# A change to a kernel

A Trainium2 kernel in raw Bass. Each change is traced through the code before it is run; then its result is given, and at the end why.

## The inputs

From the reference program:

~~~python
D_MODEL = 1024
BATCH = 1
SEQ = 256
DEPTH = 2
N_EVEN = (DEPTH + 1) // 2
N_ODD = DEPTH // 2
CONV_WIDTH = 4
NORM_EPS = 1e-6
LRU_WIDTH = D_MODEL
LRU_BLOCKS = 16
LRU_BLOCK = LRU_WIDTH // LRU_BLOCKS
LRU_C = 8.0
SSD_WIDTH = D_MODEL
SSD_HEAD_DIM = 64
SSD_HEADS = SSD_WIDTH // SSD_HEAD_DIM
SSD_GROUPS = 2
SSD_STATE = 128
SSD_CHUNK = 128
SSD_CONV_CH = SSD_WIDTH + 2 * SSD_GROUPS * SSD_STATE
REC_IN = 2 * LRU_WIDTH + SSD_WIDTH + SSD_CONV_CH + SSD_HEADS
REC_OUT = LRU_WIDTH + SSD_WIDTH
ATT_HEADS = 16
ATT_HEAD_DIM = D_MODEL // ATT_HEADS
ATT_WIDTH = ATT_HEADS * ATT_HEAD_DIM
ROPE_DIM = ATT_HEAD_DIM // 4
ROPE_THETA = 500000.0
DILATED_PATTERNS = ((128, 1), (512, 4), (2048, 16))
FFN_HIDDEN = -(-8 * D_MODEL // (3 * 256)) * 256
CHUNK = 64
Q_BLOCK = 128
MLA_HEADS = 8
MLA_Q_LORA = 512
MLA_KV_LORA = 256
MLA_NOPE = 128
MLA_ROPE = 64
MLA_V = 128
MLA_WIDTH = MLA_HEADS * MLA_V
ROPE_BASE = 10000.0
RWKV_HEAD = 64
RWKV_HEADS = D_MODEL // RWKV_HEAD
GLA_HEADS = 4
def setup_inputs(seed=0):
    out = dict(first_inputs(seed))
    for name, value in second_inputs(seed + 1).items():
        if name != "x":
            out[name + "_2"] = value
    return out
def setup_inputs(seed=0):
    import zlib
    import numpy as np
    out = dict(_drawn_inputs(seed))
    spreads = {}
    factors = {'lru_b_r': 8.0,
     'lru_b_i': 8.0,
     'att_norm': 3.026,
     'att_q_norm': 5.515,
     'att_k_norm': 5.918,
     'norm_post_2': 3.047,
     'rwkv_k_a_2': 4.559,
     'rwkv_r_k_2': 4.173}
    for name, (base, spread) in spreads.items():
        noise = np.random.default_rng([zlib.crc32(name.encode()), seed]).standard_normal(out[name].shape)
        drawn = base * np.exp(spread * noise) if base else spread * noise
        out[name] = jnp.asarray(drawn.astype(out[name].dtype))
    for name, factor in factors.items():
        out[name] = (out[name] * factor).astype(out[name].dtype)
    return out
~~~

## The kernel

This version passes the check below. Parts that the changes do not touch are left out, as marked.

~~~python
from contextlib import ExitStack
import numpy as np
import concourse.bass as bass
from concourse import mybir
F32 = mybir.dt.float32
F32R = mybir.dt.float32r
I32 = mybir.dt.int32
ALU = mybir.AluOpType
ACT = mybir.ActivationFunctionType
AX = mybir.AxisListType.X
P = 128
T = 256
TT = T // P
D = 1024
DK = D // P
COLS = 256
# ... lines 17 to 19 left out
CH = 64
# ... lines 21 to 23 left out
def constants():
# ... lines 25 to 50 left out
    half = 8
# ... lines 52 to 82 left out
def vector_rows():
# ... lines 84 to 90 left out
    at, pack, row = {}, 0, 0
    for name, n in sizes + second:
        if row + n > P or name == second[0][0]:
            pack, row = pack + 1, 0
# ... lines 95 to 97 left out
VEC_AT, FIRST_PACKS, PACKS = vector_rows()
# ... lines 99 to 108 left out
        self.sem, self.counts = sem, {}
    def due(self, eng, n=1):
        k = self.counts[id(eng)] = self.counts.get(id(eng), 0) + n
        return k
class Banks:
    def __init__(self, tiles, full, free):
        self.banks, self.filled, self.emptied = list(zip(tiles, full, free)), 0, 0
    def fill(self):
        tile, full, free = self.banks[self.filled % len(self.banks)]
        self.filled += 1
        return tile, free, full.sem
    def empty(self):
        self.emptied += 1
        return self.banks[(self.emptied - 1) % len(self.banks)]
def program(nc, A, out, stop=None):
    with ExitStack() as ctx:
        def sem(name):
            return Count(ctx.enter_context(nc.semaphore(name)))
# ... lines 127 to 182 left out
        ident, ones, ones64, half, tri = (const(n) for n in ("ident", "ones", "ones64", "half", "tri"))
        cols = buf(PACKS * P)
        def col(name, i=0, n=1):
            name, _, l = name.partition("/")
            pack, row, rows = VEC_AT[name]
            at = pack * P + row + i + (int(l) * (rows // 2) if l else 0)
            return cols[:, at:at + n]
        X = buf(DK, T)
        H = buf(DK, T)
        STAT = buf(4, T)
        biases = buf(4)
# ... lines 194 to 226 left out
        CBM = spare[:, 3 * D + 2 * P:3 * D + 4 * P].rearrange("p (a b) -> p a b", a=2)
        PREV = spare[:, 3 * D + 4 * P:4 * D + 4 * P].rearrange("p (a b) -> p a b", a=2)
# ... lines 229 to 233 left out
        assert SPLIT_AT + SPLIT + 4 * T <= AR - 2 * 3 * D - (PACKS - FIRST_PACKS) * P
# ... lines 235 to 245 left out
        VT, O, SQK = buf(TT, D), buf(DK, T), buf(DK, T)
        ROT = O
        SC, PR, PT = ([buf(CAUSAL) for _ in range(n)] for n in (2, 4, 4))
        MX, SM = [buf(TT) for _ in range(2)], [buf(TT) for _ in range(4)]
        place[0] = AR - 2 * 3 * D - (PACKS - FIRST_PACKS) * P
        at_modulation = place[0]
        ADA_W, ADA_SUM, PACK2 = buf(2, 3 * D // 2), buf(2, 3 * D // 2), buf(PACKS - FIRST_PACKS, P)
        OUT_HIGHS = [rounded(UNIT, at=at_modulation + 3 * D + 15 + n * UNIT) for n in range(HIGHS)]
        place[0] = at_modulation
        ADTRI, SEG, ECS = (buf(16, P) for _ in range(3))
        assert top_of_recurrent <= AR - 2 * 3 * D - (PACKS - FIRST_PACKS) * P
# ... lines 257 to 263 left out
        M, M_LOW = in_place(DK, T)
        GT = buf(DK, T)
        XOUT = flat(M).rearrange("p (t d) -> p t d", t=TT)
# ... lines 267 to 273 left out
        QN, KN, ZM, OM, SQM = (buf(DK, T) for _ in range(5))
        ROTM = OM[:, 0:4]
        VM = buf(TT, D)
# ... lines 277 to 282 left out
        assert place[0] <= AR - 2 * 3 * D - (PACKS - FIRST_PACKS) * P
# ... lines 284 to 286 left out
        GV = buf(TT, D)
# ... lines 288 to 321 left out
        SQT, _, RST = (buf(DK, T) for _ in range(3))
# ... lines 323 to 325 left out
        BDT, KDT, VTK, KKT = ([buf(D), None] for _ in range(4))
# ... lines 327 to 330 left out
        VTK[1], KKT[1], KDT[1] = (buf(D) for _ in range(3))
# ... lines 332 to 343 left out
        taken = [sem("half_taken_a"), sem("half_taken_b")]
# ... lines 345 to 350 left out
        vbanks = Banks(psum[2:5], [sem(f"full_for_vector_{i}") for i in range(3)],
                       [sem(f"vector_emptied_{i}") for i in range(3)])
        abanks = Banks(psum[5:8], [sem(f"full_for_scalar_{i}") for i in range(3)],
                       [sem(f"scalar_emptied_{i}") for i in range(3)])
        x_landed, first_constants, later_constants = sem("x_landed"), sem("first_constants_landed"), sem("later_constants_landed")
        scale_ready, diagonal_ready = sem("token_scale_ready"), sem("diagonal_ready")
        columns_ready, inner_free, gate_done, z_done = sem("columns_ready"), sem("inner_free"), sem("gate_done"), sem("z_done")
        first_high, first_split = sem("stage_input_high"), sem("stage_input_split")
        direct_normed, direct_high, direct_split = sem("direct_normed"), sem("direct_high"), sem("direct_split")
# ... lines 360 to 366 stand in the diff
        bv_ready = sem("bv_ready")
        condition_ready = sem("condition_ready")
        conv_fronts_zeroed = sem("conv_fronts_zeroed")
        cumulated = sem("cumulated")
# ... lines 371 to 407 left out
        merge_ready = sem("merge_ready")
        merged = sem("merged")
        normed = sem("normed")
        output_ready = sem("output_ready")
        output_written = sem("output_written")
# ... lines 413 to 419 left out
        rms_ready = sem("rms_ready")
# ... lines 421 to 426 left out
        act_squares, squares_added = sem("act_squares"), sem("squares_added")
# ... lines 428 to 436 left out
        x_ready = sem("x_ready")
# ... lines 438 to 450 left out
        pe, dve, act, gp, sp = nc.tensor, nc.vector, nc.scalar, nc.gpsimd, nc.sync
# ... lines 452 to 459 left out
        def load_first_up(l):
            sp.wait_ge(unit_used.sem, last_split[l] + 1)
            for s in range(2):
                for to, frm in ffn_up[l].loads(s, WHOLE_UP[s]):
                    sp.dma_start(to, frm).then_inc(landed[s].sem, 16)
        def load_up(l):
            job, turns = ffn_up[l], turns_before[l]
            with sp.Fori(1, UPS) as j:
                for s in range(2):
                    sp.wait_ge(lo_ready[s].sem, j + turns)
                    for to, frm in job.loads(j * 2 + s, WHOLE_UP[s]):
                        sp.dma_start(to, frm).then_inc(landed[s].sem, 16)
        def load_down(l):
            job, turns = ffn_down[l], turns_before[l]
            for q in range(2):
                sp.wait_ge(lo_ready[q].sem, turns + UPS)
                for to, frm in job.loads(q, WHOLE_DOWN[q]):
                    sp.dma_start(to, frm).then_inc(landed[q].sem, 16)
            with sp.Fori(1, DK // 2) as j:
                for q in range(2):
                    sp.wait_ge(lo_ready[1].sem, j * 2 + (turns + UPS + q - 1))
                    for to, frm in job.loads(j * 2 + q, WHOLE_DOWN[q]):
                        sp.dma_start(to, frm).then_inc(landed[q].sem, 16)
        def landed_before(job, s):
            return 16 * sum(j.per for j in all_jobs if j.at < job.at for i in range(j.n) if (j.at + i) % 2 == s)
        def halves(s, job):
            return (job.at + job.n + 1 - s) // 2
# ... lines 487 to 493 left out
        class Stream:
            def __init__(self, n, units, rhs, loads, kt=DK, width=P, by_token=False, high=None, per=1, highs=None):
                self.n, self.units, self.rhs, self.loads, self.kt, self.width = n, units, rhs, loads, kt, width
                self.by_token, self.high, self.per, self.highs = by_token, high, per, highs or UNIT_HIGH
            def through(self, more=0):
                return self.first + self.units - 1 + more
# ... lines 500 to 510 left out
        def load_units(job):
            for i in range(job.units):
                u = job.first + i
                if u >= RAWS:
                    sp.wait_ge(unit_used.sem, u - RAWS + 1)
                for to, frm in job.loads(i, UNIT_RAW[u % RAWS].rearrange("p (k c) -> p k c", k=job.kt)):
                    sp.dma_start(to, frm).then_inc(unit_landed[u % RAWS].sem, 16)
                if u == RAWS - 1:
                    load_rows_and_constants()
        def multiply_units(job, units=None, pieces=None, after=None):
            units = list(range(job.units) if units is None else units)
            if pieces:
                first_units_by_pieces(job, *pieces)
                units = units[2:]
            for i in units:
                multiply_unit(job, i)
                if after:
                    after(i)
        def first_units_by_pieces(job, ready, n):
# ... lines 530 to 534 left out
            for k in range(0, job.kt, 2):
                pe.wait_ge(ready.sem, ready.due(pe, n))
                for i in range(2):
                    u = job.first + i
                    w = high_view(job, u), raw_view(job, u, UNIT_LOW)
                    for a, b in ((0, 0), (0, 1), (1, 0)):
                        for kk in (k, k + 1):
                            last = pe.matmul(psum[s][:, i * T:i * T + T], w[a][:, kk, :], job.rhs[b][:, kk, :],
                                             start=(i, kk, a, b) == (0, 0, 0, 0), stop=kk == job.kt - 1 and a == 1, skip_group_check=True)
                    if k == job.kt - 2:
                        last.then_inc(unit_used.sem, 1)
        def multiply_unit(job, i):
            tiles = max(1, job.width // P)
# ... lines 548 to 557 left out
            if job.by_token:
                pieces = x[0].shape[1] // job.kt
                at = i % pieces * job.kt
                for n in range(job.width // COLS):
                    half = i // pieces if pieces > 1 else i * (job.width // COLS) + n
                    s, rounds = (job.at + half) % 2, (job.at + half) // 2
                    if at == 0 and rounds:
                        pe.wait_ge(taken[s].sem, rounds)
                    for t in range(TT):
                        for k in range(job.kt):
                            for a, b in passes:
                                begins = (at + k, a, b) == (0, 0, 0) and (t == 0 or pieces == 1)
                                ends = at + k == x[0].shape[1] - 1 and (a, b) == passes[-1]
                                last = pe.matmul(psum[s][:, t * COLS:t * COLS + COLS], x[b][:, at + k, t * P:t * P + P],
                                                 w[a][:, k, n * COLS:n * COLS + COLS], start=begins, stop=ends, skip_group_check=True)
            else:
                for m in range(i * tiles, i * tiles + tiles):
# ... lines 575 to 577 left out
                    c = min(P, job.width)
                    cols = slice((m - i * tiles) * P, (m - i * tiles) * P + c)
# ... lines 580 to 589 left out
        def high_act(through):
            while high_by_act[0] and high_by_act[0][0] <= through:
                high_parts(act, lambda to, frm: act.activation(to, frm, ACT.Copy), high_by_act[0].pop(0), unit_high_s)
        def split_v(through):
            while split_left[0] and split_left[0][0] <= through:
                u = split_left[0].pop(0)
                done = unit_high if job_of[u].high == "vector" else unit_high_s
                if done is unit_high:
                    high_parts(dve, dve.tensor_copy, u, unit_high)
                dve.wait_ge(done.sem, done.due(dve))
                raw = raw_view(job_of[u], u, UNIT_RAW)
                dve.tensor_tensor(raw_view(job_of[u], u, UNIT_LOW), raw, high_view(job_of[u], u).bitcast(F32), ALU.subtract)\
                   .then_inc(unit_low.sem, 1)
        def take_units(eng, job, step, before=None, only=None):
# ... lines 604 to 631 left out
        def add_to_x(i, bank, done, rounds):
            dve.tensor_tensor(two(X, i), bank, two(X, i), ALU.add).then_inc(done, 1)
        def sums_pe(sq, nt, groups=1, ready=squares_ready):
            for g in range(groups):
                bank, free, done = abanks.fill()
                pe.wait_ge(free.sem, free.due(pe))
                for k in range(nt):
                    if k % 2 == 0:
                        pe.wait_ge(ready.sem, ready.due(pe))
                    last = pe.matmul(bank[:, 0:T], ones, sq[:, g * nt + k, :], start=k == 0, stop=k == nt - 1)
                last.then_inc(done, 1)
        def sum_pair_pe(bank, sq, k, nt):
            pe.wait_ge(act_squares.sem, act_squares.due(pe))
            pe.matmul(bank[:, 0:T], ones, sq[:, k, :], start=k == 0, stop=False)
            return pe.matmul(bank[:, 0:T], ones, sq[:, k + 1, :], start=False, stop=k + 2 == nt)
        def added_squares_pe(bank, sq):
            pe.wait_ge(squares_added.sem, squares_added.due(pe, 2))
            for k in range(2):
                pe.matmul(bank[:, 0:T], ones, sq[:, k, :], start=k == 0, stop=False)
        def last_squares_pe(bank, sq):
            pe.wait_ge(act_squares.sem, act_squares.due(pe, DK // 2))
# ... lines 653 to 658 stand in the diff
            added_squares_pe(bank, H)
# ... lines 660 to 675 stand in the diff
            for k in range(0, n, 2):
                dve.tensor_tensor(sq[:, k:k + 2, :], src[:, k:k + 2, :], src[:, k:k + 2, :], ALU.mult)\
                   .then_inc(squares_ready.sem, 1)
            dve.wait_ge(squares_ready.sem, squares_ready.due(dve, n // 2))
        def gained_high_act(k, gain):
            act.activation(H_PARTS[0][:, k, :], X[:, k, :], ACT.Copy, scale=gain(k))\
               .then_inc(first_high.sem, 1)
        def gained_low_v(ks, gain):
            for k in ks:
                dve.wait_ge(first_high.sem, first_high.due(dve))
                dve.scalar_tensor_tensor(H_PARTS[1][:, k, :], X[:, k, :], gain(k), H_PARTS[0][:, k, :].bitcast(F32), ALU.mult, ALU.subtract)\
                   .then_inc(first_split.sem, 1)
        def square_pair_act(i):
            act.activation(two(H, i), two(X, i), ACT.Square)\
               .then_inc(act_squares.sem, 1)
        def stage_parts_act(job, gain, next_highs=None):
# ... lines 692 to 705 left out
        def shift_act(l):
            for k in range(DK):
                act.wait_ge(scaled.sem, scaled.due(act))
                act.activation(HX[0][:, k, :], H[:, k, :], ACT.Identity, bias=MODS[l][:, k:k + 1])\
                   .then_inc(layer_high.sem, 1)
        def layer_raw_act(l):
            act.wait_ge(layer_split.sem, (DK + 1) * l + DK)
            for k in range(DK):
                act.activation(H[:, k, :], H[:, k, :], ACT.Identity, bias=MODS[l][:, k:k + 1])\
                   .then_inc(layer_raw.sem, 1)
        def head_sums_pe(sq, nt, banks, wait=True):
            if wait:
                pe.wait_ge(head_squares.sem, head_squares.due(pe))
            for k in range(0, nt, 2):
                bank, free, done = banks.fill()
                pe.wait_ge(free.sem, free.due(pe))
                pe.matmul(bank, ones64, flat(sq[:, k:k + 2, :]), start=True, stop=True).then_inc(done, 1)
        def turn_pe(pieces, banks):
            for i in range(0, len(pieces), 4):
                bank, free, done = banks.fill()
                pe.wait_ge(free.sem, free.due(pe))
                for n, x in enumerate(pieces[i:i + 4]):
                    last = pe.transpose(bank[:, n * P:n * P + P], x, ident)
                last.then_inc(done, 1)
# ... lines 730 to 764 left out
        def softplus_act(a):
            act.wait_ge(softplus_in.sem, softplus_in.due(act))
            act.activation(a, a, ACT.Exp)\
# ... lines 768 to 778 left out
        rec_xb0, rec_xb1 = first_proj(w_in, 1, 3 * D, "vector"), first_proj(w_in, 5, 3 * D + COLS, "scalar")
        rec_x = first_proj(w_in, 4, 0, "scalar")
        rec_dt = Stream(2, 1, HX, unit_columns(w_in, 4608, 16), high="vector", width=16)
        rec_gate = first_proj(w_in, 4, D, "vector")
        rec_za, rec_zb = first_proj(w_in, 1, 2 * D, "vector"), first_proj(w_in, 3, 2 * D + COLS, "scalar")
        rec_oa = Stream(4, 8, MIX[:, 0:DK], unit_columns(A["rec_w_out"][0], 0))
        rec_ob = Stream(4, 8, (DIRECT_HIGH, DIRECT_LOW), unit_columns(A["rec_w_out"][0], 0, P, DK), high="scalar", highs=OUT_HIGHS)
        att_q, att_k = (first_proj(w_qkv, 4, n * D, "scalar", H_PARTS) for n in range(2))
        att_v = [Stream(2, 4, H_PARTS, token_columns(w_qkv, 2 * D + n * 512), kt=4, width=COLS, high="scalar", by_token=True) for n in range(2)]
# ... lines 788 to 872 left out
        def attend_pe(heads, score, value, turned, taken, meanwhile):
            for i in range(heads + 4):
                if i < heads:
                    bank, free, done = vbanks.fill()
                    pe.wait_ge(free.sem, free.due(pe))
                    score(i, [bank[:, rows] for rows in ROWS]).then_inc(done, 1)
# ... lines 879 to 890 left out
        def attend_v(heads, scale, mask, sc, mx, sm, take):
            for i in range(heads + 4):
# ... lines 893 to 903 left out
                if 1 <= i <= heads:
                    dve.wait_ge(probs_ready.sem, probs_ready.due(dve))
                    sums = sm[(i - 1) % 3]
# ... lines 907 to 920 left out
        def attend_act(heads, sc, pr, pt, mx, sm, meanwhile):
            for i in range(heads + 4):
# ... lines 923 to 929 left out
                if i < heads:
                    act.wait_ge(scores_ready.sem, scores_ready.due(act))
                    n = i % 2
                    for t in range(TT):
                        sig = probs_ready if t else scalar_step
                        act.activation(pr[i % 3][:, ROWS[t]], sc[n][:, ROWS[t]], ACT.Exp, bias=mx[n][:, t:t + 1],
                            scale=-1.0, accum_out=sm[i % 3][:, t:t + 1])\
# ... lines 937 to 1023 left out
        def attend_pairs_act():
            def exponentials(h):
                act.wait_ge(scores_ready.sem, scores_ready.due(act))
                for t in range(TT):
                    sig = probs_ready if t else scalar_step
                    act.activation(PR[h % 4][:, ROWS[t]], SC[h % 2][:, ROWS[t]], ACT.Exp, bias=MX[h % 2][:, t:t + 1],
                        scale=-1.0, accum_out=SM[h % 4][:, t:t + 1])\
# ... lines 1031 to 1094 left out
        def ssd_decays_pe(t, groups):
# ... lines 1096 to 1100 left out
            for h in groups:
                bank, free, done = vbanks.fill()
                pe.wait_ge(free.sem, free.due(pe))
                pe.matmul(bank, ones, flat(ADTRI[:, h:h + 4, :]), start=True, stop=True).then_inc(done, 1)
        def ssd_tokens_pe(t):
            here = slice(t * P, t * P + P)
# ... lines 1107 to 1132 left out
        def out_and_squares_pe(job, sq, pieces=None):
            bank, done = out_but_last_squares_pe(job, sq, pieces)
            last_squares_pe(bank, sq).then_inc(done, 1)
        def first_out_but_last_squares_pe():
            bank, free, done = abanks.fill()
            pe.wait_ge(free.sem, free.due(pe))
            def sum_before_last(i):
                if i in (3, 5, 7):
                    sum_pair_pe(bank, H, i - 3, DK)
            multiply_units(rec_ob, None, (direct_split, 1), sum_before_last)
            return bank, done
        def out_but_last_squares_pe(job, sq, pieces=None, begun=False, summed_at=6):
            bank, free, done = abanks.fill()
            pe.wait_ge(free.sem, free.due(pe))
            def sum_before_last(i):
                if i == summed_at:
                    added_squares_pe(bank, sq)
# ... lines 1150 to 1196 left out
        def ffn_pe(l, sums, summed):
# ... lines 1198 to 1208 left out
            if l == 0:
                sum_pair_pe(sums, H, DK - 2, DK).then_inc(summed, 1)
            else:
                last_squares_pe(sums, H).then_inc(summed, 1)
# ... lines 1213 to 1242 left out
        def modulation_pe(l):
# ... lines 1244 to 1247 left out
            sums = flat(ADA_SUM)
# ... lines 1249 to 1279 left out
        def mla_pe(j, l):
# ... lines 1281 to 1305 left out
            def score(h, bank):
                for t in range(TT):
                    here = slice(t * P, t * P + P)
# ... lines 1309 to 1516 left out
        def rwkv_pe(j):
# ... lines 1518 to 1521 left out
            for k in range(DK):
                bank, free, done = abanks.fill()
                pe.wait_ge(free.sem, free.due(pe))
                pe.matmul(bank[:, 0:T], flat(W2)[:, k * P:k * P + P], WL[:, 1:], start=True, stop=True)
                pe.matmul(bank[:, T:], flat(W2)[:, D + k * P:D + k * P + P], WL[:, 1:], start=True, stop=True).then_inc(done, 1)
# ... lines 1527 to 1539 left out
            for h in range(0, 4, 2):
                bank, free, done = vbanks.fill()
# ... lines 1542 to 1548 left out
        def gla_pe(j):
# ... lines 1550 to 1555 left out
            def turn_keys(t):
                turn_pe([KTE[:, h, t * P:t * P + P] for h in range(4)], abanks)
            def inner_scores(t):
                here = slice(t * P, t * P + P)
                bank, free, done = vbanks.fill()
                pe.wait_ge(free.sem, free.due(pe))
                for h in range(4):
                    last = pe.matmul(bank[:, h * P:h * P + P], KINV[:, h, here], GX[:, h, here], start=True, stop=True)
                last.then_inc(done, 1)
            def chunk_state(t, c):
                for h in range(0, 4, 2):
                    bank, free, done = vbanks.fill()
# ... lines 1568 to 1571 left out
            def heads_of_tile(t):
                pe.wait_ge(gla_states.sem, gla_states.due(pe))
                for h in range(0, 4, 2):
                    bank, free, done = vbanks.fill()
# ... lines 1576 to 1606 left out
        def _(_pe):
# ... lines 1608 to 1610 left out
            for l in range(2):
                j = second[l]
                sums_pe(H, DK, ready=act_squares)
                if l == 0:
                    modulation_pe(1)
# ... lines 1616 to 1625 stand in the diff
                sig = by if by and n == 3 else vector_step
                dve.scalar_tensor_tensor(dst[:, k, :], src[:, k, n:n + T], col(w, n * nt + k),
                    dst[:, k, :], ALU.mult, ALU.add)\
                   .then_inc(sig.sem, 1)
                dve.wait_ge(sig.sem, sig.due(dve))
        def take_in_v():
# ... lines 1632 to 1634 left out
            dve.memset(biases[:, 0:1], EPS)\
               .then_inc(vector_step.sem, 1)
            dve.wait_ge(vector_step.sem, vector_step.due(dve))
            dve.memset(biases[:, 1:2], GN_EPS)\
               .then_inc(vector_step.sem, 1)
            dve.wait_ge(vector_step.sem, vector_step.due(dve))
            dve.memset(biases[:, 2:3], 1.0)\
# ... lines 1642 to 1652 left out
            for k in range(0, DK, 2):
                bank, full, free = vbanks.empty()
                dve.wait_ge(full.sem, full.due(dve))
                dve.tensor_copy(flat(X[:, k:k + 2, :]), bank)\
# ... lines 1657 to 1669 left out
            for k in range(0, DK, 2):
                bank, _, free = abanks.banks[k // 2 % len(abanks.banks)]
# ... lines 1672 to 1679 left out
        def conv_streams_v():
# ... lines 1681 to 1692 left out
            dve.tensor_scalar(DCOL, AROW[:, 2, 0:16:2], half[:, 0:1], None, ALU.mult)\
               .then_inc(vector_step.sem, 1)
            dve.wait_ge(vector_step.sem, vector_step.due(dve))
            dve.scalar_tensor_tensor(DCOL, AROW[:, 2, 1:16:2], half[:, 1:2], DCOL, ALU.mult, ALU.add)\
# ... lines 1697 to 1705 left out
        def rec_v():
# ... lines 1707 to 1725 left out
            split_v(rec_gate.through())
# ... lines 1727 to 1730 left out
            split_v(rec_za.through())
# ... lines 1732 to 1747 left out
            split_v(rec_zb.through())
# ... lines 1749 to 1771 left out
            dve.wait_ge(rms_ready.sem, rms_ready.due(dve))
# ... lines 1773 to 1815 left out
        def ssd_decays_v(t, through=None):
# ... lines 1817 to 1878 left out
        def ssd_operand_v(t):
            here = slice(t * P, t * P + P)
# ... lines 1881 to 1898 left out
        def ssd_out_v(t):
            here = slice(t * P, t * P + P)
# ... lines 1901 to 1918 left out
        def ffn_v(l):
# ... lines 1920 to 1950 left out
            dve.wait_ge(rms_ready.sem, rms_ready.due(dve))
# ... lines 1952 to 2040 left out
        def scaled_halves_v(job, dst, more, only):
            def step(i, bank, done, rounds):
                dve.tensor_tensor(two(dst, i), bank, over(STAT[:, 0, :], 2, T), ALU.mult).then_inc(done, 1)
# ... lines 2044 to 2066 left out
        def attention_v():
            dve.wait_ge(later_constants.sem, later_constants.due(dve, 16))
            split_v(att_q.first + 3)
            dve.wait_ge(rms_ready.sem, rms_ready.due(dve))
# ... lines 2071 to 2134 left out
        def merge_v(job, tmp, more, after=None):
# ... lines 2136 to 2145 left out
        def mla_v(j, l):
# ... lines 2147 to 2156 left out
            for x, high, low, nt, row, gain in ((CQ, CQ_HIGH, CQ_LOW, 4, 0, "mla_q_norm"), (CKV, CKV_HIGH, CKV_LOW, 2, 1, "mla_kv_norm")):
                split_v(j["gl"].through(more))
                more += 2
                dve.wait_ge(rms_ready.sem, rms_ready.due(dve))
# ... lines 2161 to 2293 left out
        def state_values_v(c):
            rows = slice(c * CH, c * CH + CH)
# ... lines 2296 to 2534 left out
        def gla_v(j, l):
# ... lines 2536 to 2573 left out
            def heads_of_tile(t):
                here = slice(t * P, t * P + P)
                for h in range(0, 4, 2):
                    bank, full, free = vbanks.empty()
                    dve.wait_ge(full.sem, full.due(dve))
                    dve.tensor_copy(OG[:, 2 * h:2 * h + 4, here], bank.rearrange("p (a b) -> p a b", a=4))\
# ... lines 2580 to 2583 left out
            split_v(j["gz"].through())
# ... lines 2585 to 2601 left out
            dve.wait_ge(rms_ready.sem, rms_ready.due(dve))
            for k in range(0, DK, 2):
                for n in range(2):
                    dve.scalar_tensor_tensor(OG[:, k + n, :], OG[:, k + n, :], col(n2("gla_norm"), n), STAT[:, k // 2, :], ALU.mult, ALU.mult)\
# ... lines 2606 to 2614 left out
            merge_v(j["go"], TMPG, 3, lambda i: split_piece_v(M_HIGH, M_LOW, M, 2 * i, 2, merge_ready))
# ... lines 2616 to 2620 left out
        def layer_scales_v(l):
# ... lines 2622 to 2626 left out
            dve.wait_ge(vector_step.sem, vector_step.due(dve))
            dve.scalar_tensor_tensor(GPRE[l], MOD[:, 8:16], 1.0, col(n2("norm_pre"), 0, 8), ALU.add,
                ALU.mult)\
               .then_inc(vector_step.sem, 1)
            dve.wait_ge(vector_step.sem, vector_step.due(dve))
# ... lines 2632 to 2637 stand in the diff
                dve.nop().then_inc(free.sem, 1)
                free.due(dve)
            take_in_v()
            rec_v()
            ffn_v(0)
# ... lines 2643 to 2645 left out
            for l in range(2):
                j = second[l]
                split_v(j["cq"].first + 2)
                dve.wait_ge(rms_ready.sem, rms_ready.due(dve))
                for k in range(DK):
                    dve.scalar_tensor_tensor(H[:, k, :], X[:, k, :], GPRE[l][:, k:k + 1], STAT[:, 0, :], ALU.mult, ALU.mult)\
# ... lines 2652 to 2659 left out
                    dve.nop().then_inc(second_begins.sem, 1)
                mla_v(j, l)
                rwkv_v(j, l)
                gla_v(j, l)
# ... lines 2664 to 2673 stand in the diff
                       .then_inc(vector_step.sem, 1)
                    dve.wait_ge(vector_step.sem, vector_step.due(dve))
                    dve.tensor_tensor(X[:, k:k + 2, :], X[:, k:k + 2, :], QN[:, k:k + 2, :], ALU.add)\
                       .then_inc(x_ready.sem, 1)
                    dve.wait_ge(x_ready.sem, x_ready.due(dve))
        def take_in_act():
# ... lines 2680 to 2682 left out
            for name, (pack, row, n) in first_vectors.items():
                load_row(act, PACK[row:row + n, pack, :], rows_of(name), inputs_landed)
        def load_rows_and_constants():
            for n, name in enumerate(("ssd_dt_bias", "ssd_a_log", "ssd_d")):
                sp.dma_start(AROW[:, n, :], A[name][0].partition_broadcast(P)).then_inc(rows_landed.sem, 16)
            sp.wait_ge(lru_weights_zeroed.sem, lru_weights_zeroed.due(sp))
            for n, name in enumerate(("lru_w_r", "lru_w_i")):
                w = A[name][0].rearrange("(k e) i j -> e i k j", e=2)
                for e in range(2):
                    sp.dma_start(BD[64 * e:64 * e + 64, n, :, 64 * e:64 * e + 64], w[e]).then_inc(lru_weights_landed.sem, 16)
            sp.dma_start(cst[:, FIRST_CONST:], A["const"][:, FIRST_CONST:]).then_inc(later_constants.sem, 16)
        def token_norm_act():
            act.wait_ge(biases_set.sem, biases_set.due(act))
            act.wait_ge(x_landed.sem, x_landed.due(act, 16))
            for t in range(TT):
                act.activation(flat(G)[:, t * D:t * D + D], XIN[:, t, :], ACT.Square, accum_out=SUMS[:, t:t + 1])\
                   .then_inc(scalar_step.sem, 1)
                act.wait_ge(scalar_step.sem, scalar_step.due(act))
            act.activation(SUMS, SUMS, ACT.Ln, bias=biases[:, 0:1], scale=1.0 / D)\
               .then_inc(scalar_step.sem, 1)
            act.wait_ge(scalar_step.sem, scalar_step.due(act))
            act.activation(RSTD, SUMS, ACT.Exp, scale=-0.5)\
# ... lines 2705 to 2707 left out
            for k in range(0, DK, 2):
                bank, full, free = abanks.empty()
                act.wait_ge(full.sem, full.due(act))
                for n in range(2):
                    act.activation(HX[0][:, k + n, :], bank[:, n * T:n * T + T], ACT.Copy, scale=col("rec_norm", k + n))\
                       .then_inc(first_high.sem, 1)
        def keep_and_tap(raw, dst, w, b, half=0):
            def step(i, bank, done, rounds):
                i += half
                act.activation(two(raw, i, 3), bank, ACT.Copy).then_inc(done, 1)
                act.wait_ge(done, rounds + 1)
                for k in (2 * i, 2 * i + 1):
                    act.activation(dst[:, k, :], raw[:, k, 0:T], ACT.Identity, bias=col(b, k), scale=col(w, k))\
# ... lines 2721 to 2731 left out
        def rec_act():
# ... lines 2733 to 2736 left out
            act.activation(AROW[:, 1, :], AROW[:, 1, :], ACT.Exp)\
# ... lines 2738 to 2746 left out
            for k in range(DK):
                bank, full, free = abanks.empty()
                act.wait_ge(full.sem, full.due(act))
                act.activation(RG[:, k, :], bank[:, 0:T], ACT.Sigmoid, bias=col("lru_b_r", k))\
                   .then_inc(scalar_step.sem, 1)
                act.wait_ge(scalar_step.sem, scalar_step.due(act))
                act.activation(IG[:, k, :], bank[:, T:], ACT.Sigmoid, bias=col("lru_b_i", k))\
# ... lines 2754 to 2757 left out
            for k in range(DK):
                act.activation(LRU_A[:, k, :], RG[:, k, :], ACT.Exp, scale=LAMN[:, k:k + 1])\
# ... lines 2760 to 2766 left out
            for k in range(DK):
                act.activation(RG[:, k, :], RG[:, k, :], ACT.Tanh, scale=LAMD[:, k:k + 1])\
# ... lines 2769 to 2793 left out
            act.activation(LAST, LAST, ACT.Exp)\
               .then_inc(scalar_step.sem, 1)
            act.wait_ge(scalar_step.sem, scalar_step.due(act))
            act.activation(flat(SEG), flat(SEG), ACT.Exp)\
# ... lines 2798 to 2803 left out
            for k in range(DK):
                sig = direct_ready if k == DK - 1 else scalar_step
                act.activation(XD[:, k, :], XBC[:, k, :], ACT.Copy, scale=DCOL[:, k:k + 1])\
# ... lines 2807 to 2828 left out
            for k in range(0, DK, 2):
                act.wait_ge(gated.sem, gated.due(act))
                act.activation(UU[:, k:k + 2, :], XD[:, k:k + 2, :], ACT.Square)\
                   .then_inc(act_squares.sem, 1)
# ... lines 2833 to 2852 left out
        def head_scales_act(through=None):
# ... lines 2854 to 2930 left out
        def rwkv_act(j, l):
            n2 = lambda n: f"{n}_2/{l}"
            act.wait_ge(lora_zeroed.sem, lora_zeroed.due(act))
            act.dma_start(flat(W2)[0:64, 0:D], A["rwkv_w2_2"][l]).then_inc(lora_weights.sem, 16)
            act.dma_start(flat(W2)[64:128, D:2 * D], A["rwkv_a2_2"][l]).then_inc(lora_weights.sem, 16)
# ... lines 2936 to 2997 left out
            def keep_level_operands(t, half):
                bank, full, free = abanks.empty()
                act.wait_ge(full.sem, full.due(act))
                act.activation(flat(TURNED[t][:, half * 8:half * 8 + 8, :]), bank, ACT.Copy)\
# ... lines 3002 to 3005 left out
                act.activation(GN[t][:, half * 4:half * 4 + 4, :], bank[:, 0:T].rearrange("p (h c) -> p h c", h=4), ACT.Copy)\
# ... lines 3007 to 3014 left out
            for n in range(1, 6):
                for half in range(2):
                    keep_level_operands(0, half)
# ... lines 3018 to 3033 left out
            for k in range(0, DK, 2):
                bank, full, free = abanks.empty()
                act.wait_ge(full.sem, full.due(act))
                act.activation(flat(RST[:, k:k + 2, :]), bank, ACT.Ln, bias=biases[:, 1:2],
                    scale=1.0 / 64)\
                   .then_inc(free.sem, 1)
                act.wait_ge(free.sem, free.due(act))
            act.activation(flat(RST), flat(RST), ACT.Exp, scale=-0.5)\
               .then_inc(head_rms.sem, 1)
            act.wait_ge(head_rms.sem, head_rms.due(act))
        def gla_act(j, l):
# ... lines 3045 to 3050 left out
            act.activation(flat(GE), flat(GE), ACT.Exp)\
               .then_inc(scalar_step.sem, 1)
            act.wait_ge(scalar_step.sem, scalar_step.due(act))
            act.activation(flat(GE), flat(GE), ACT.Ln, bias=biases[:, 2:3])\
# ... lines 3055 to 3059 left out
            act.activation(flat(GE), flat(GC), ACT.Exp, scale=1.0 / 16)\
               .then_inc(scalar_step.sem, 1)
            act.wait_ge(scalar_step.sem, scalar_step.due(act))
            act.activation(flat(GY), flat(GC), ACT.Exp, scale=-1.0 / 16)\
               .then_inc(scalar_step.sem, 1)
            act.wait_ge(scalar_step.sem, scalar_step.due(act))
            act.activation(flat(GD), flat(GD), ACT.Exp, scale=1.0 / 16)\
               .then_inc(scalar_step.sem, 1)
            act.wait_ge(scalar_step.sem, scalar_step.due(act))
            act.activation(EL, flat(GC).rearrange("p (c t) -> p c t", t=CH)[:, :, CH - 1], ACT.Exp,
                scale=1.0 / 16)\
               .then_inc(gla_exps.sem, 1)
            act.wait_ge(gla_exps.sem, gla_exps.due(act))
            high_act(j["ro"].through())
            take_units(act, j["gv"], keep_tokens(GV))
            take_units(act, j["gz"], keep(GZ, ACT.Silu), only=range(2))
            for t in range(TT):
                bank, full, free = abanks.empty()
                act.wait_ge(full.sem, full.due(act))
                for c in range(2):
                    sig = free if c else scalar_step
                    act.activation(flat(KTT[t][c]), bank, ACT.Copy, scale=half[:, c:c + 1])\
# ... lines 3082 to 3089 left out
            rms_act(256, 4, 0, j["gc"].first + 3)
            take_units(act, j["gc"], keep(GT, ACT.Sigmoid), high_before(j["gc"], 2))
            logarithms_act()
            high_act(j["go"].through())
        @block.scalar
        def _(_a):
            for _, _, free in abanks.banks:
# ... lines 3097 to 3103 left out
            for l in range(2):
                j = second[l]
                rms_act(D)
# ... lines 3107 to 3115 left out
                def square_and_scale(i, bank, done, rounds):
                    act.activation(two(SQM, i), bank, ACT.Square).then_inc(act_squares.sem, 1)
                    act.activation(QN[:, 2 * i, :], bank[:, 0, :], ACT.Copy, scale=GPOST[l][:, 2 * i:2 * i + 1])\
                       .then_inc(scalar_step.sem, 1)
                    act.wait_ge(scalar_step.sem, scalar_step.due(act))
# ... lines 3121 to 3139 stand in the diff
            gp.wait_ge(second_rows_zeroed.sem, 1)
            for name, (pack, row, n) in second_vectors.items():
                load_row(gp, PACK2[row:row + n, pack - FIRST_PACKS, :], rows_of(name), second_rows_landed)
            def add_squares_g(sq):
                act_squares.due(gp)
                for i in (1, 2):
                    gp.wait_ge(act_squares.sem, act_squares.due(gp))
                    gp.tensor_tensor(sq[:, 0:2, :], sq[:, 0:2, :], sq[:, 2 * i:2 * i + 2, :], ALU.add)\
                      .then_inc(squares_added.sem, 1)
                    gp.wait_ge(squares_added.sem, squares_added.due(gp))
                act_squares.due(gp)
            gp.wait_ge(ssd_buffers_free.sem, 1)
            act_squares.due(gp, DK // 2)
            for l in range(2):
                w = A["ada_w_2"][l].rearrange("(k p) n -> k p n", p=P)
                n = 3 * D // 2
                for k in range(DK):
# ... lines 3157 to 3160 left out
                    if (l, k) == (0, 0):
                        act_squares.due(gp, DK // 2)
# ... lines 3163 to 3166 left out
            for l in range(2):
                act_squares.due(gp, DK // 2)
                attend_g(8, MPR, MSM)
                add_squares_g(SQM)
        @block.sync
        def _(_s):
            sp.dma_start(XIN, A["x"][0].rearrange("(t p) d -> p t d", p=P)).then_inc(x_landed.sem, 16)
# ... lines 3174 to 3176 left out
                        load_first_up(l)
                    load_units(j)
                load_up(l)
                load_down(l)
# ... lines 3181 to 3191 stand in the diff
         "ffn_w_down", "c_2", "positions_2", "ada_w_2", "ada_b_2", "norm_pre_2", "norm_post_2", "w_in_2",
         "rwkv_mu_2", "mla_q_norm_2", "mla_kv_norm_2", "mla_w_uq_2", "mla_w_ukv_2", "mla_w_o_2", "rwkv_w0_2",
         "rwkv_w2_2", "rwkv_a0_2", "rwkv_a2_2", "rwkv_k_k_2", "rwkv_k_a_2", "rwkv_r_k_2", "rwkv_ln_w_2",
         "rwkv_ln_b_2", "rwkv_w_o_2", "gla_w2_2", "gla_b_2", "gla_norm_2", "gla_w_o_2", "w_out_2"]
def kernel(**inputs):
# ... lines 3197 to 3206 left out
    out = nc.dram_tensor("out_x", (1, T, D), F32, kind="ExternalOutput").ap()
# ... lines 3208 to 3210 left out
~~~

## The check

Each version is built for the chip and then run in the instruction-level simulator with its race detector on. The run must end, and the outputs must be finite and agree with the reference within bounds. A version can fail by a data race, a semaphore race, a deadlock, NaN or inf, wrong values, a read of memory that it has not written, or a refusal by the build. The simulator fills memory that was never written with NaN and refuses most reads of bytes that still belong to an earlier tile.

## Change 1, to the kernel above

~~~diff
--- before.py
+++ after.py
@@ -360,7 +360,7 @@
         inner_used, direct_ready, gated = sem("inner_used"), sem("direct_ready"), sem("gated")
         conv_begun, lru_mixed, ssd_buffers_free = sem("conv_begun"), sem("lru_mixed"), sem("ssd_buffers_free")
         a_exp = sem("a_exp")
-        a_ready = sem("a_ready")
+        x_turned = sem("x_turned")
         angles_ready = sem("angles_ready")
         biases_set = sem("biases_set")
         branch_ready = sem("branch_ready")
@@ -653,6 +653,37 @@
             for k in range(DK - 2, DK):
                 last = pe.matmul(bank[:, 0:T], ones, sq[:, k, :], start=False, stop=k == DK - 1)
             return last
+        def token_squares_pe(bank, sq, ks):
+            for t in range(TT):
+                for k in ks:
+                    last = pe.matmul(bank[:, t:t + 1], sq[:, k, t * P:t * P + P], ones[:, 0:1],
+                                     start=(t, k) == (0, 0), stop=k == DK - 1, skip_group_check=True)
+            return last
+        def last_out_pe(job):
+            bank, free, done = abanks.fill()
+            pe.wait_ge(free.sem, free.due(pe))
+            def sum_before_last(i):
+                if i == 6:
+                    pe.wait_ge(squares_added.sem, squares_added.due(pe, 2))
+                    token_squares_pe(bank, SQM, range(2))
+            multiply_units(job, None, (merge_ready, 1), sum_before_last)
+            pe.wait_ge(x_ready.sem, DK // 2)
+            def turn_four(x, half, t, banks):
+                turn_pe([x[:, half * 4 + k, t * P:t * P + P] for k in range(4)], banks)
+            for t in range(TT):
+                turn_four(X, 0, t, abanks)
+            pe.wait_ge(act_squares.sem, act_squares.due(pe, DK // 2))
+            token_squares_pe(bank, SQM, range(DK - 2, DK)).then_inc(done, 1)
+            pe.wait_ge(taken[0].sem, halves(0, job) - 1)
+            pe.wait_ge(taken[1].sem, halves(1, job) - 1)
+            for t in range(TT):
+                turn_four(QN, 0, t, vbanks)
+            for t in range(TT):
+                turn_four(X, 1, t, abanks)
+            pe.wait_ge(taken[0].sem, halves(0, job))
+            pe.wait_ge(taken[1].sem, halves(1, job))
+            for t in range(TT):
+                turn_four(QN, 1, t, vbanks)
         def layer_squares_pe():
             bank, free, done = abanks.fill()
             pe.wait_ge(free.sem, free.due(pe))
@@ -660,16 +691,16 @@
             last_squares_pe(bank, H).then_inc(done, 1)
         def logarithms_act():
             act.preload_act_table_set("natural_log_exp_and_others")
-        def rms_act(n, groups=1, row=0, through=None):
+        def rms_act(n, groups=1, row=0, through=None, width=T, summed=None):
             for g in range(row, row + groups):
-                bank, full, free = abanks.empty()
+                bank, full, free = summed or abanks.empty()
                 act.wait_ge(full.sem, full.due(act))
-                act.activation(STAT[:, g, :], bank[:, 0:T], ACT.Ln, bias=biases[:, 0:1], scale=1.0 / n)\
+                act.activation(STAT[:, g, 0:width], bank[:, 0:width], ACT.Ln, bias=biases[:, 0:1], scale=1.0 / n)\
                    .then_inc(free.sem, 1)
                 act.wait_ge(free.sem, free.due(act))
             if through is not None:
                 high_act(through)
-            act.activation(STAT[:, row:row + groups, :], STAT[:, row:row + groups, :], ACT.Exp, scale=-0.5)\
+            act.activation(STAT[:, row:row + groups, 0:width], STAT[:, row:row + groups, 0:width], ACT.Exp, scale=-0.5)\
                .then_inc(rms_ready.sem, 1)
             act.wait_ge(rms_ready.sem, rms_ready.due(act))
         def squares_v(src, sq, n):
@@ -1616,10 +1647,10 @@
                 mla_pe(j, l)
                 rwkv_pe(j)
                 gla_pe(j)
-                out_and_squares_pe(j["out"], SQM, (merge_ready, 1))
-            for k in range(0, DK, 2):
-                pe.wait_ge(x_ready.sem, (DK + k) // 2 + 1)
-                turn_pe([X[:, k + n, t * P:t * P + P] for t in range(TT) for n in range(2)], abanks)
+                if l == 0:
+                    out_and_squares_pe(j["out"], SQM, (merge_ready, 1))
+                else:
+                    last_out_pe(j["out"])
         def conv_v(src, k, nt, w, dst, by=None):
             dve.wait_ge(conv_begun.sem, conv_begun.due(dve))
             for n in range(1, 4):
@@ -2632,6 +2663,19 @@
             dve.tensor_tensor(GPOST[l], MOD[:, 16:24], col(n2("norm_post"), 0, 8), ALU.mult)\
                .then_inc(scales_ready.sem, 1)
             dve.wait_ge(scales_ready.sem, scales_ready.due(dve))
+        def write_output_v():
+            for half in range(2):
+                for t in range(TT):
+                    bank, full, free = vbanks.empty()
+                    dve.wait_ge(full.sem, full.due(dve))
+                    dve.wait_ge(x_turned.sem, x_turned.due(dve))
+                    rows = XOUT[:, t, half * 512:half * 512 + 512]
+                    done = output_ready if half else free
+                    dve.scalar_tensor_tensor(rows, bank, STAT[:, 0, t:t + 1], rows, ALU.mult, ALU.add)\
+                       .then_inc(done.sem, 1)
+                    if half == 0:
+                        dve.wait_ge(free.sem, free.due(dve))
+                        dve.nop().then_inc(output_ready.sem, 1)
         @block.vector
         def _(_v):
             for _, _, free in vbanks.banks:
@@ -2664,10 +2708,13 @@
                 if l == 0:
                     layer_scales_v(1)
                 split_v(j["out"].through())
+                if l:
+                    dve.wait_ge(rms_ready.sem, rms_ready.due(dve))
+                    write_output_v()
+                    continue
                 dve.wait_ge(taken[0].sem, halves(0, j["out"]))
                 dve.wait_ge(taken[1].sem, halves(1, j["out"]))
-                if l == 0:
-                    split_v(j["out"].through(1))
+                split_v(j["out"].through(1))
                 dve.wait_ge(rms_ready.sem, rms_ready.due(dve))
                 for k in range(0, DK, 2):
                     dve.tensor_tensor(QN[:, k:k + 2, :], QN[:, k:k + 2, :], over(STAT[:, 0, :], 2, T), ALU.mult)\
@@ -3121,19 +3168,23 @@
                     act.activation(QN[:, 2 * i + 1, :], bank[:, 1, :], ACT.Copy, scale=GPOST[l][:, 2 * i + 1:2 * i + 2])\
                        .then_inc(done, 1)
                 take_units(act, j["out"], square_and_scale, high_before(j["out"], 2))
-                rms_act(D)
                 if l == 0:
+                    rms_act(D)
                     for k in range(0, DK, 2):
                         act.wait_ge(x_ready.sem, k // 2 + 1)
                         act.activation(H[:, k:k + 2, :], X[:, k:k + 2, :], ACT.Square)\
                            .then_inc(act_squares.sem, 1)
-            for k in range(0, DK, 2):
-                bank, full, free = abanks.empty()
-                act.wait_ge(full.sem, full.due(act))
-                act.activation(XOUT[:, :, k * P:(k + 2) * P], bank.rearrange("p (t c) -> p t c", t=TT), ACT.Copy)\
-                   .then_inc(free.sem, 1)
-                act.wait_ge(free.sem, free.due(act))
-                act.nop().then_inc(output_ready.sem, 1)
+            sums = abanks.empty()
+            for half in range(2):
+                for t in range(TT):
+                    bank, full, free = abanks.empty()
+                    act.wait_ge(full.sem, full.due(act))
+                    act.activation(XOUT[:, t, half * 512:half * 512 + 512], bank, ACT.Copy)\
+                       .then_inc(free.sem, 1)
+                    act.wait_ge(free.sem, free.due(act))
+                    act.nop().then_inc(x_turned.sem, 1)
+                    if (half, t) == (0, 0):
+                        rms_act(D, width=TT, summed=sums)
         @block.gpsimd
         def _(_p):
             gp.memset(flat(PACK2), 0.0).then_inc(second_rows_zeroed.sem, 1)
@@ -3181,11 +3232,12 @@
             for l in range(2):
                 for j in second[l].values():
                     load_units(j)
-            for n in range(2):
-                here = slice(n * D // 2, (n + 1) * D // 2)
-                sp.wait_ge(output_ready.sem, output_ready.due(sp, 2))
-                sp.dma_start(out[0].rearrange("(t p) d -> p t d", p=P)[:, :, here], XOUT[:, :, here]).then_inc(output_written.sem, 16)
-            sp.wait_ge(output_written.sem, 32)
+            for n in range(2 * TT):
+                half, t = n // TT, n % TT
+                here = slice(half * 512, half * 512 + 512)
+                sp.wait_ge(output_ready.sem, output_ready.due(sp))
+                sp.dma_start(out[0, t * P:t * P + P, here], XOUT[:, t, here]).then_inc(output_written.sem, 16)
+            sp.wait_ge(output_written.sem, 16 * 2 * TT)
 NAMES = ["x", "rec_norm", "rec_w_in", "lru_conv_w", "lru_conv_b", "lru_w_r", "lru_b_r", "lru_w_i", "lru_b_i",
          "lru_lambda", "ssd_conv_w", "ssd_conv_b", "ssd_dt_bias", "ssd_a_log", "ssd_d", "ssd_norm", "rec_w_out",
          "att_norm", "att_w_qkv", "att_q_norm", "att_k_norm", "att_w_out", "ffn_norm", "ffn_w_gate_up",
~~~

### Trace

1. The diff in order.
- The name `a_ready` is replaced by `x_turned`, so the semaphore count is unchanged.
- `token_squares_pe` and `last_out_pe` are new. They touch one `abanks` bank for sums, `SQM`, `X`, `QN`, both bank rings, `taken` and `x_ready`.
- `rms_act` gains `width` and `summed`.
- The PE block calls `last_out_pe` at l = 1, and the four final `X` turns go.
- `write_output_v` is new on DVE: `vbanks`, `STAT`, `XOUT`, `output_ready`. The l = 1 branch skips the `taken` waits and the `QN`/`X` updates.
- ACT copies turned `X` into `XOUT` and runs `rms_act` between copies.
- SP stores four [128, 512] pieces.

2. `a_ready`: does another line use it? No printed line does; `a_exp` is a separate name. Many lines are left out, so this rests on what is printed.

3. `token_squares_pe` shapes. Stationary is `sq[:, k, t*P:t*P+P]` (128 × 128), moving is `ones[:, 0:1]`, output is `bank[:, t:t+1]`, 128 partitions by one fp32 column. `out[token] = sum over features`, so each token's sum lies on its own partition. `SQM` and `ones` were already paired in a matmul and are only swapped.

4. Written bits. The first call has ks = 0, 1. At (t, k) = (0, 0) `start` is true and clears the bank's bits; all four quadrants are written. (0, 1) adds into column 0. (1, 0) has `start` false and its bit is clear, so it overwrites; (1, 1) adds. The second call, ks = 6, 7, never starts and adds in both columns. The Trainium skill's PSUM page gives exactly this rule: the first matmul in the bank clears, and later groups on disjoint columns overwrite where clear. Does another matmul touch the bank between the calls? Units go to `psum[s]`, and the two `X` turns take the next two ring banks. No.

5. Are the right squares summed? `add_squares_g` adds pairs 1 and 2 into `sq[:, 0:2]`, and PE waits `squares_added` by 2 at i == 6. Squares 6 and 7 are waited by `act_squares.due(pe, DK // 2)`. The totals consumed on PE are 2 and 4, those of the old `added_squares_pe` and `last_squares_pe`, so no count drifts.

6. Ring order in `abanks`, calling the sums bank A0. PE fills A0, A1 (X half 0, t 0), A2 (half 0, t 1), A0 (half 1, t 0), A1 (half 1, t 1): five fills. ACT calls `empty()` once for `sums` (A0), then A1, A2, A0, A1: five. The `full` waits on A0 are taken in order: `rms_act` first, then half 1. The tuple `summed` is truthy, so no extra `empty()` occurs.

7. Does this deadlock? ACT finishes `take_units`, then waits on A1. PE reaches that turn after the units and `x_ready >= 4`. PE fills A1 and A2, finds `act_squares` done, and closes A0. ACT copies A1, then Ln on A0 frees it and Exp raises `rms_ready`. PE turns QN half 0 into V0 and V1, then X half 1 into A0 (just freed) and A1 (freed by its copy), then QN half 1 into V2 and V0. V0 needs DVE's free from half 0, t 0, which needs only V0 full, `x_turned` 1 and `rms_ready`. All occur without the later PE work. No cycle.

8. `x_ready`: the l = 0 DVE loop raises it four times, for k = 0, 2, 4, 6, and ACT waits 1 to 4 on it. The old final wait began at 5, which agrees that four come from layer 0. So `DK // 2` means `X` is complete, and at l = 1 the printed code no longer writes `X`.

9. `QN` reads. With job.n = 4, `halves(s, job)` is two more than before the job for either s, whether `at` is even or odd. Thus `halves - 1` on both means output halves 0 and 1 are taken, i.e. k = 0..3. `done` is raised by the second `QN` copy, and the first is waited through `scalar_step`. Half 1 waits the full counts, k = 4..7. Covered.

10. `XOUT` is `flat(M)`, and the out job reads the merged parts of M, perhaps in the same bytes. Could ACT's first copy overwrite a part still being multiplied? PE issues every unit before the first turn, and MATMULs complete in program order on TensorE, so A1's full increment follows the last unit. DVE's splitting of M precedes `merge_ready`, which PE waited on. `QN` cannot share these bytes, since it is written while those units run. Ordered.

11. DVE's new instruction: `bank` is the only PSUM tensor, `STAT[:, 0, t:t+1]` is a [P, 1] scalar, `rows` is SBUF fp32, in place at the same elements. Legal. `bank` holds features half*512..+511 for tokens of t, the same rectangle as `rows`. ACT wrote `rows` before its `x_turned` nop, which follows a wait on the copy's own `free`. `x_turned.due` runs 1, 2, 3, 4 in the same (half, t) order.

12. Arithmetic: before, `QN * rstd + X`, then turned. Now `X^T + rstd[token] * QN^T`, with `rstd = exp(-0.5 ln(sum/D + eps))` in `STAT[:, 0, 0:2]`. The same value. Both Ln and Exp write width 2 before DVE's `rms_ready` wait.

13. Are the removed `taken` waits on DVE needed? DVE no longer reads `QN`; it reads `vbanks` after PE's full. Not needed. Is the missing `free` increment at half 1 harmful? V2 and V0 are not filled again in the printed code.

14. `output_ready`: half 0 raises it by a nop after waiting the write's `free`; half 1 by the instruction itself. All four come from DVE, whose queue is strict FIFO, and SP waits 1, 2, 3, 4 in the same order. SP ends at 16·2·2 = 64, the sum of four DMAs.

15. PSUM banks: ACT on A0 or A1 and DVE on V0 meet PE only in banks guarded by full and free. PE's second A0 call precedes its `done`, which ACT waits on.

16. Weighing: no fault follows from the printed lines. The riskiest access is ACT's copy into `XOUT` over M, closed by the turns standing after `multiply_units` in `last_out_pe`; next is the A0 hand-over, closed by `summed=sums`. What remains open is an unseen use of `a_ready`. The forecast is a pass.

Verdict before the run: it passes the check (chance of passing: 88 in 100).

### Result

The version passed the check. It also gave the right result on a Trainium2 chip.

## Why change 1 passed

A near version failed with a data race:

~~~text
PsumBankConflict: PSUM bank conflict (core 0): PE WRITE(bank4) and the earlier DVE READ(bank4) both use PSUM bank 4, partitions 0-31, and nothing orders them: the earlier instruction is DVE instruction #1715 and engine PE is only synchronized with DVE instructions through #1714.
[cut]
~~~

From that version to this one:

~~~diff
--- before.py
+++ after.py
@@ -2671,7 +2671,10 @@
                     dve.wait_ge(x_turned.sem, x_turned.due(dve))
                     rows = XOUT[:, t, half * 512:half * 512 + 512]
-                    dve.scalar_tensor_tensor(rows, bank, STAT[:, 0, t:t + 1], rows, ALU.mult, ALU.add)                       .then_inc(output_ready.sem, 1)
+                    done = output_ready if half else free
+                    dve.scalar_tensor_tensor(rows, bank, STAT[:, 0, t:t + 1], rows, ALU.mult, ALU.add)\
+                       .then_inc(done.sem, 1)
                     if half == 0:
-                        dve.nop().then_inc(free.sem, 1)
+                        dve.wait_ge(free.sem, free.due(dve))
+                        dve.nop().then_inc(output_ready.sem, 1)
         @block.vector
         def _(_v):
~~~

The place most easily broken is the reuse of a `vbanks` bank. The ring holds three tiles, `psum[2:5]`, and `last_out_pe` fills it four times with `turn_four(QN, ...)`, so the fourth fill writes the bank DVE reads for half 0, t 0. PE's wait on `free` must therefore mean that this read has completed. Here `done = output_ready if half else free` puts the increment on the `scalar_tensor_tensor` itself, and the nop that raises `output_ready` comes only after `dve.wait_ge(free.sem, free.due(dve))`.

The near version put `output_ready` on the arithmetic and `free` on a following `dve.nop()` with no wait. Its message says PE's write to bank 4 is synchronized with DVE only through #1714, while the read is #1715: the nop gave PE no order after the read. The pair is likely the half 0, t 0 read and the fourth fill; the message does not name the lines.

The rule is on the Trainium skill's PSUM page: a nop is a sequencer instruction, so its increment can fire while the engine instruction is in flight. Half 1 raises no `free`, and no printed line refills those banks.

The trace in hindsight. The forecast was right. Step 14 came nearest to the deciding fact, "a nop after waiting the write's `free`", but used it for the store order. Step 15 closed the bank hazard with "guarded by full and free", without noting that here `free` sits on the reading instruction; step 7 used the same `free` only to exclude a deadlock. The ring counts in steps 6, 7 and 13 recount correctly: five fills of `abanks`, four of `vbanks`.

Step 2 rested on left-out lines; the run settles that no other use of `a_ready` broke it. Step 9's `job.n = 4` and step 8's claim that `X` is not written later also rest partly on unprinted lines; the pass and the chip result show no harm from either.

To carry over. When a change hands a PSUM bank back to the PE, check that the increment the PE waits on proves the read of the bank complete, for example by sitting on the instruction that reads the bank, or on a nop issued after a wait for that read's completion, and count the ring's fills to see which bank comes round again.
